# A change to a kernel

A Trainium2 kernel in Tile. Each change is traced through the code before it is run; then its result is given, and at the end why.

## The inputs

From the reference program:

~~~python
D_MODEL = 1024
BATCH = 1
SEQ = 256
DEPTH = 1
GRID_W = 64
D_MIX = D_MODEL
HEAD_DIM = 64
N_Q_HEADS = 8
N_KV_HEADS = 2
GQA_GROUP = N_Q_HEADS // N_KV_HEADS
ATTN_W = N_Q_HEADS * HEAD_DIM
KV_W = N_KV_HEADS * HEAD_DIM
LRU_W = D_MIX - ATTN_W
LRU_BLOCKS = 8
LRU_BW = LRU_W // LRU_BLOCKS
LRU_C = 8.0
CONV_W = 4
CONV_PAD_L = 2
ROPE_THETA = 10000.0
ROPE_HALF = HEAD_DIM // 2
Q_BLOCK = 128
N_EXPERTS = 32
TOP_K = 4
D_FF = D_MODEL
SWIGLU_ALPHA = 1.702
SWIGLU_LIMIT = 7.0
MOE_BLOCK = 256
NORM_EPS = 1e-5
IN_W = ATTN_W + 2 * KV_W + 2 * LRU_W
kernel_name = 'hybrid_attn_rglru_moe_encoder'
_drawn_inputs = setup_inputs
def setup_inputs(seed: int = 0) -> dict:
    key = jax.random.key(seed)
    ks = jax.random.split(key, 32)
    f32 = jnp.float32
    L = DEPTH
    def nrm(k, shape, fan_in):
        return jax.random.normal(k, shape, f32) * (fan_in ** -0.5)
    def gain(k, shape):
        return 1.0 + 0.05 * jax.random.normal(k, shape, f32)
    def bias(k, shape, s=0.01):
        return s * jax.random.normal(k, shape, f32)
    u = jax.random.uniform(ks[10], (L, 2, LRU_W), f32, minval=0.9, maxval=0.999)
    sgm = u ** (1.0 / LRU_C)
    lru_lam = jnp.log(sgm) - jnp.log1p(-sgm)
    return {
        'x': jax.random.normal(ks[0], (BATCH, SEQ, D_MODEL), f32),
        'norm1_g': gain(ks[1], (L, D_MODEL)),
        'w_in': nrm(ks[2], (L, D_MODEL, IN_W), D_MODEL),
        'q_norm_g': gain(ks[3], (L, HEAD_DIM)),
        'k_norm_g': gain(ks[4], (L, HEAD_DIM)),
        'conv_w': nrm(ks[5], (L, CONV_W, LRU_W), CONV_W),
        'conv_b': bias(ks[6], (L, LRU_W)),
        'lru_wa': nrm(ks[7], (L, 2, LRU_BLOCKS, LRU_BW, LRU_BW), LRU_BW),
        'lru_ba': bias(ks[8], (L, 2, LRU_W), 0.1),
        'lru_wi': nrm(ks[9], (L, 2, LRU_BLOCKS, LRU_BW, LRU_BW), LRU_BW),
        'lru_bi': bias(ks[11], (L, 2, LRU_W), 0.1),
        'lru_lam': lru_lam,
        'attn_out_g': gain(ks[12], (L, ATTN_W)),
        'lru_out_g': gain(ks[13], (L, LRU_W)),
        'w_out': nrm(ks[14], (L, D_MIX, D_MODEL), D_MIX),
        'norm2_g': gain(ks[15], (L, D_MODEL)),
        'w_router': nrm(ks[16], (L, D_MODEL, N_EXPERTS), D_MODEL),
        'b_router': bias(ks[17], (L, N_EXPERTS)),
        'w_gate': nrm(ks[18], (L, N_EXPERTS, D_MODEL, D_FF), D_MODEL),
        'b_gate': bias(ks[19], (L, N_EXPERTS, D_FF)),
        'w_up': nrm(ks[20], (L, N_EXPERTS, D_MODEL, D_FF), D_MODEL),
        'b_up': bias(ks[21], (L, N_EXPERTS, D_FF)),
        'w_down': nrm(ks[22], (L, N_EXPERTS, D_FF, D_MODEL), D_FF),
        'b_down': bias(ks[23], (L, N_EXPERTS, D_MODEL)),
        'final_g': gain(ks[24], (D_MODEL,)),
    }
def setup_inputs(seed=0):
    import zlib
    import numpy as np
    out = dict(_drawn_inputs(seed))
    spreads = {}
    factors = {'b_gate': 8.0, 'b_up': 23.963, 'b_down': 8.0}
    for name, (base, spread) in spreads.items():
        noise = np.random.default_rng([zlib.crc32(name.encode()), seed]).standard_normal(out[name].shape)
        drawn = base * np.exp(spread * noise) if base else spread * noise
        out[name] = __import__('jax').numpy.asarray(drawn.astype(out[name].dtype))
    for name, factor in factors.items():
        out[name] = (out[name] * factor).astype(out[name].dtype)
    return out
~~~

## The kernel

This version passes the check below. Parts that the changes do not touch are left out, as marked.

~~~python
import math
from contextlib import ExitStack
import numpy as np
import concourse.bass as bass
import concourse.tile as tile
from concourse import mybir
from concourse.masks import make_identity
F32 = mybir.dt.float32
BF = mybir.dt.bfloat16
I32 = mybir.dt.int32
F32R = mybir.dt.float32r
AF = mybir.ActivationFunctionType
OP = mybir.AluOpType
AX = mybir.AxisListType
PSUM = bass.MemoryType.PSUM
ET = mybir.EngineType
D = 1024
T = 256
NT = T // 128
KC = D // 128
NH = 8
NKV = 2
HD = 64
LW = 512
LC = LW // 128
E = 32
TOPK = 4
FF = 1024
# ... lines 29 to 56 left out
def bc(ap, shape):
    return ap.to_broadcast(shape)
def body(ctx, tc, A, out):
    nc = tc.nc
    V, S, G, PE = nc.vector, nc.scalar, nc.gpsimd, nc.tensor
    ring = ctx.enter_context(tc.tile_pool(name="ring", bufs=RING))
    cst = ctx.enter_context(tc.tile_pool(name="cst", bufs=1))
    ctx.enter_context(tc.manual_schedule())
    def slot(shape, dt=F32):
        return ring.tile(shape, dt, name="w", tag="w")
    prm = cst.tile([128, NCOL], F32, name="prm")
    nc.sync.dma_start(prm, A["pack_a"])
    x1 = cst.tile([128, NT, D], F32, name="x1")
    x_d = A["x"][0].rearrange("(t p) d -> p t d", p=128)
    for t in range(NT):
        nc.sync.dma_start(x1[:, t, :], x_d[:, t, :])
    w_in_d = A["w_in"][0].rearrange("(k p) n -> p k n", p=128)
    wi = {}
    def load_w_in(i, parts=1):
        wi[i] = slot([128, KC, 256])
        n = KC // parts
        for j in range(parts):
            nc.sync.dma_start(wi[i][:, j * n:(j + 1) * n, :], w_in_d[:, j * n:(j + 1) * n, i * 256:(i + 1) * 256])
    load_w_in(3, 2)
    load_w_in(4)
    wrb = cst.tile([128, KC + 1, E], F32, name="wrb")
    wr, br = wrb[:, 0:KC], wrb[:, KC]
    fgrow = cst.tile([KC, 128], F32, name="fgrow")
    scr = slot([128, NT, D])
    b3 = cst.tile([96, 2, FF], BF, name="b3")
# ... lines 87 to 93 left out
    V.memset(ones, 1.0)
    upper = cst.tile([128, 128], F32, name="upper")
    rstd2 = cst.tile([128, NT, 1], F32, name="rstd2")
    iota = cst.tile([128, 4, 64], F32, name="iota")
# ... lines 98 to 105 stand in the diff
        G.iota(iota, pattern=[[1, 256]], base=1, channel_multiplier=0, allow_small_or_imprecise_dtypes=True)
        G.tensor_tensor(e4, ident[0:96, 0:32], ident[0:96, 32:64], OP.add)
        G.tensor_tensor(emask, e4, ident[0:96, 64:96], OP.add)
        G.tensor_tensor(wr, wr, bc(pcols("norm2_g", KC)[:, :, None], [128, KC, E]), OP.mult)
    pos = cst.tile([128, NT, E], F32, name="pos")
    gates = cst.tile([128, NT, E], F32, name="gates")
    cnti = cst.tile([1, E], I32, name="cnti")
# ... lines 113 to 116 left out
    def rsqrt(pool, ss, n, scale, eps):
# ... lines 118 to 120 left out
        V.tensor_scalar(v, ss, scale, eps, op0=OP.mult, op1=OP.add)
        yi = y.bitcast(I32)
        V.tensor_scalar(yi, v.bitcast(I32), 1, None, op0=OP.logical_shift_right)
        V.tensor_tensor(yi, magic[:, :n], yi, OP.subtract)
        for _ in range(3):
            V.tensor_tensor(q, y, y, OP.mult)
            V.scalar_tensor_tensor(q, q, -0.5, v, op0=OP.mult, op1=OP.mult)
            V.scalar_tensor_tensor(y, q, 1.5, y, op0=OP.add, op1=OP.mult)
        return y
    w_out_d = A["w_out"][0].rearrange("(c k p) n -> c p k n", k=2, p=128)
    srcs = [A[n][0].rearrange("e (c k p) n -> e c p k n", k=2, p=128) for n in ("w_gate", "w_up", "w_down")]
    plan = [("o", 0, c) for c in (0, 1, 2, 3)] + [(m, e, c) for e in range(E) for m in range(3) for c in range(4)]
    loaded = {}
    def prefetch(n):
        for _ in range(n):
            m, e, c = plan.pop(0)
            s = slot([128, 2, D])
            nc.sync.dma_start(s, w_out_d[c] if m == "o" else srcs[m][e, c])
            loaded[m, e, c] = s
    def weights(m, e):
        while (m, e, 3) not in loaded:
            prefetch(1)
# ... lines 143 to 146 left out
    front(tc, ctx, A, g)
    experts(tc, A, out, g)
def front(tc, outer, A, g):
    nc = tc.nc
    V, S, G, PE = nc.vector, nc.scalar, nc.gpsimd, nc.tensor
    cst, slot, x1, wi = g["cst"], g["slot"], g["x1"], g["wi"]
# ... lines 153 to 159 stand in the diff
    with ExitStack() as ctx:
        fr = ctx.enter_context(tc.tile_pool(name="fr", bufs=1))
        pctx = ctx.enter_context(ExitStack())
        pp = pctx.enter_context(tc.tile_pool(name="pf", bufs=8, space=PSUM))
        def ps(shape, dt=F32):
            return pp.tile(shape, dt, name="ps", tag="ps")
        pw = ps([128, 128])
        for _ in range(14):
            PE.transpose(pw, ident, ident)
        pkb = fr.tile([128, 384 + 4 * LC * 64], F32, name="pkb")
        nc.sync.dma_start(pkb, A["pack_b"])
        rope = pkb[:, 0:256].rearrange("p (t c d) -> p t c d", t=NT, c=2)
        qkg = pkb[:, 256:384].rearrange("p (u d) -> p u d", u=2)
        wg = pkb[:, 384:].rearrange("p (k d c j) -> p k d c j", k=2, d=2, c=LC)
        load_w_in(2)
        load_w_in(0)
        ss1 = fr.tile([128, NT], F32, name="ss1")
        xT = slot([128, KC, T])
        xH = slot([128, KC, T], F32R)
        xL = slot([128, KC, T], F32R)
        S.activation(ss1, ones[:, 0:NT], AF.Square)
        lam = pcols("lru_lam", 8)
        cc = fr.tile([128, 8], F32, name="cc")
        cch = fr.tile([128, 8], F32, name="cch")
        e1 = fr.tile([128, 8], F32, name="e1")
        e2 = fr.tile([128, 8], F32, name="e2")
        e3 = fr.tile([128, 8], F32, name="e3")
        S.activation(e1, lam, AF.Abs)
        S.activation(e1, e1, AF.Exp, scale=-1.0)
        V.tensor_scalar(e2, e1, 2.0, None, op0=OP.add)
# ... lines 190 to 192 left out
        V.tensor_scalar(e3, e2, 1.0 / 17, 1.0 / 15, op0=OP.mult, op1=OP.add)
        for n in (13, 11, 9):
            V.tensor_tensor(e3, e3, e2, OP.mult)
            V.tensor_scalar(e3, e3, 1.0 / n, None, op0=OP.add)
# ... lines 197 to 203 stand in the diff
            r = []
            for kg in range(2):
                p = ps([128, 4, 128])
                for k in range(4):
                    kk = kg * 4 + k
                    PE.transpose(p[:, k, :], x1[:, t, kk * 128:(kk + 1) * 128], ident)
# ... lines 210 to 213 left out
        for i, p in enumerate(px):
            t, kg = i // 2, i % 2
            qd = (slice(None), slice(kg * 4, kg * 4 + 4), slice(t * 128, (t + 1) * 128))
            V.tensor_tensor(xT[qd], p, bc(pcols("norm1_g", 4, kg * 4)[:, :, None], [128, 4, 128]), OP.mult)
            S.activation(xH[qd], xT[qd], AF.Copy)
            G.tensor_tensor(xL[qd], xT[qd], xH[qd].bitcast(F32), OP.subtract)
        rstd1 = rsqrt(fr, ss1, NT, 1.0 / D, 1e-5)
        for n in (7, 5, 3, 1):
            V.tensor_tensor(e3, e3, e2, OP.mult)
            V.tensor_scalar(e3, e3, 1.0 / n, None, op0=OP.add)
        V.scalar_tensor_tensor(e3, e3, -8.0, e1, op0=OP.mult, op1=OP.mult)
        V.tensor_scalar(e2, lam, 0.0, 4.0, op0=OP.min, op1=OP.mult)
        V.tensor_tensor(cc, e3, e2, OP.add)
        V.tensor_scalar(cch, cc, 0.5, None, op0=OP.mult)
        hb = fr.tile([128, 16], F32, name="hb")
# ... lines 229 to 237 stand in the diff
        def proj_channel(i, h):
            p = ps([128, T])
            cs = slice(h * 128, (h + 1) * 128)
            if i not in wh:
                for k in range(KC):
                    PE.matmul(p, lhsT=wi[i][:, k, cs], rhs=xT[:, k, :], start=k == 0, stop=k == KC - 1)
# ... lines 244 to 247 left out
        def proj_high(p, i, h):
            cs = slice(h * 128, (h + 1) * 128)
            for k in range(KC):
                PE.matmul(p, lhsT=wh[i][:, k, cs], rhs=xH[:, k, :], start=k == 0, stop=False)
                PE.matmul(p, lhsT=wh[i][:, k, cs], rhs=xL[:, k, :], start=False, stop=False)
        def proj_low(p, i, h):
            cs = slice(h * 128, (h + 1) * 128)
            for k in range(KC):
                PE.matmul(p, lhsT=wl[i][:, k, cs], rhs=xH[:, k, :], start=False, stop=k == KC - 1)
        def conv_tap(c, p):
            V.tensor_tensor(xu[:, c, 2:2 + T], p, rbc, OP.mult)
            S.activation(xc[:, c, :], xu[:, c, 0:T], AF.Identity, scale=pcol("conv_w", c),
                         bias=pcol("conv_b", c))
        def conv_sum(c):
# ... lines 262 to 267 stand in the diff
            PE.matmul(pb[:, t, :], lhsT=bc(rstd1[:, t:t + 1], [128, 128]), rhs=ident, start=True, stop=True)
        split_high(4)
        split_low(4, G)
        S.activation(rbc, pb.rearrange("p a b -> p (a b)"), AF.Copy)
# ... lines 272 to 277 stand in the diff
            proj_high(p23[c], 4, c)
        for c in range(2):
# ... lines 280 to 296 stand in the diff
            G.tensor_tensor(tq[:, t], rope[:, t], bc(qkg[:, 0:1, :], [128, 2, HD]), OP.mult)
            G.tensor_tensor(rope[:, t], rope[:, t], bc(qkg[:, 1:2, :], [128, 2, HD]), OP.mult)
        tk = rope
        split_low(1, G)
        hq = slot([128, NT, 768])
        rr = scr[:, 0, 0:768].rearrange("p (u n) -> p u n", u=3)
        def proj_token(i):
            p = ps([128, NT, 256])
            for t in range(NT):
                ts = slice(t * 128, (t + 1) * 128)
                for k in range(KC):
                    PE.matmul(p[:, t, :], lhsT=xL[:, k, ts], rhs=wh[i][:, k, :], start=k == 0, stop=False)
                    PE.matmul(p[:, t, :], lhsT=xH[:, k, ts], rhs=wh[i][:, k, :], start=False, stop=False)
                for k in range(KC):
                    PE.matmul(p[:, t, :], lhsT=xH[:, k, ts], rhs=wl[i][:, k, :], start=False, stop=k == KC - 1)
            return p
        def head_ss(lo, n, dst):
            for t in range(NT):
                h = hq[:, t, lo:lo + n * HD]
# ... lines 316 to 348 stand in the diff
        split_high(6)
        split_low(6, G)
        for c in range(2, LC):
            for d in range(2):
                gates_act(c, d, gates_z(c, d))
# ... lines 354 to 360 stand in the diff
            kh = hq[:, t, 512:640].rearrange("p (h d) -> p h d", d=HD)
            V.tensor_tensor(kh, kh, bc(rk[:, t * 2:t * 2 + 2, None], [128, 2, HD]), OP.mult)
            a, b = rr[:, 1, 0:128], rr[:, 2, 0:128]
            for x_, u in ((a, 0), (b, 1)):
                V.tensor_tensor(x_.rearrange("p (h d) -> p h d", d=HD), kh, bc(tk[:, t, u:u + 1, :], [128, 2, HD]),
# ... lines 366 to 368 left out
            for u in range(2):
                o4 = kd[:, t, :, u].rearrange("p h (a f i) -> p h a f i", f=2, i=16)
                V.tensor_tensor(o4[..., 0, :], a4[..., 0, :], b4[..., 1, :], OP.subtract)
                V.tensor_tensor(o4[..., 1, :], a4[..., 1, :], b4[..., 0, :], OP.add)
        rp = scr[:, 1, 0:512].rearrange("p (u n) -> p u n", u=2)
        def rope_ss(t):
            h = hq[:, t, 256:512]
            V.tensor_tensor(rr[:, 0], h, h, OP.mult)
            V.tensor_reduce(ssq[:, t, 4:8], rr[:, 0].rearrange("p (h d) -> p h d", d=HD), axis=AX.X, op=OP.add)
        def rope_q(i, eng, t0=None):
            lo = i * 256
            w = rp if i == 0 else rr[:, 1:3]
            for t in range(NT) if t0 is None else (t0,):
                src = hq[:, t, lo:lo + 256].rearrange("p (h d) -> p h d", d=HD)
                a, b = w[:, 0], w[:, 1]
                for x_, u in ((a, 0), (b, 1)):
                    eng.tensor_tensor(x_.rearrange("p (h d) -> p h d", d=HD), src,
                                      bc(tq[:, t, u:u + 1, :], [128, 4, HD]), OP.mult)
# ... lines 387 to 389 left out
                eng.tensor_tensor(o4[:, :, 0, :], a4[:, :, 0, :], b4[:, :, 1, :], OP.subtract)
                eng.tensor_tensor(o4[:, :, 1, :], a4[:, :, 1, :], b4[:, :, 0, :], OP.add)
# ... lines 392 to 415 left out
        at = pkb[:, 384:896].rearrange("p (c q) -> p c q", c=LC)
# ... lines 417 to 421 left out
        def scores(t, v):
            pv = [ps([128, 2, T]) for _ in range(2)]
            for jj in range(2):
                for u in range(2):
                    sl = slice(u * 64, u * 64 + 64)
# ... lines 427 to 429 left out
        def score_exp(t, v, pv):
# ... lines 431 to 436 left out
            for h in range(4):
                hh = 4 * v + h
                S.activation(pb[:, 0, h, :], pv[h % 2][:, h // 2, :], AF.Exp, scale=f[:, h:h + 1],
                             bias=mx[:, t, hh:hh + 1], accum_out=sm[:, t, hh:hh + 1])
# ... lines 441 to 449 left out
        def p_trans(pb):
            pr = pb[:, 0]
            pT = pb[:, 1].rearrange("p h (kc q) -> p h kc q", kc=2)
            for hh in range(2):
                p = ps([128, 2, 2, 128])
# ... lines 455 to 457 left out
                S.activation(pT[:, 2 * hh:2 * hh + 2], p, AF.Copy)
        def attend(t, v, pb):
            if t not in pso:
                pso[t] = ps([128, 4, 128]) if t == 0 else pt_([128, 4, 128], "pu", 1)
# ... lines 462 to 469 left out
        def attend_end(t):
            po = pso[t]
            V.tensor_tensor(mT[:, 0:4, t * 128:(t + 1) * 128], po,
                            bc(pcols("attn_out_g", 4)[:, :, None], [128, 4, 128]), OP.mult)
            S.activation(at, po, AF.Square)
        def attend_sum():
            at1 = fr.tile([128, 128], F32, name="at1")
            V.tensor_reduce(at1, at.rearrange("p c q -> p q c"), axis=AX.X, op=OP.add)
            return at1
        def attend_ss(t, at1):
# ... lines 480 to 485 stand in the diff
                V.tensor_tensor(TI[:, d], TI[:, d], TH[:, d], OP.mult)
            else:
                G.tensor_tensor(TI[:, d], TI[:, d], TH[:, d], OP.mult)
                G.tensor_tensor(TH[:, d], AA[:, d], TI[:, d], OP.mult)
                G.tensor_tensor(TI[:, d], TI[:, d], TH[:, d], OP.add)
        def lru_scan(d):
            for c in range(LC):
                a, b, o = AA[:, d, c, :], TI[:, d, c, :], TH[:, d, c, :]
                if d == 1:
                    a, b, o = a[:, ::-1], b[:, ::-1], o[:, ::-1]
                V.tensor_tensor_scan(o, a, b, 0.0, op0=OP.mult, op1=OP.add)
        prefetch(2)
        pq = [proj_token(0), proj_token(1)]
        for t in range(NT):
            V.tensor_scalar(hq[:, t, 0:256], pq[0][:, t, :], rstd1[:, t:t + 1], None, op0=OP.mult)
        head_ss(0, 4, ssq[:, :, 0:4])
        rope_q(0, G)
        k_trans()
        gates_ti(2)
        gates_ti(3)
        for d in range(2):
            S.activation(TH[:, d], TH[:, d], AF.Sqrt, scale=-1.0)
        S.activation(e1, e1, AF.Tanh)
# ... lines 509 to 512 left out
        rq = rsqrt(fr, ssq.rearrange("p a b -> p (a b)"), NT * NH, 1.0 / HD, 1e-6)
        pg0 = [proj_channel(5, c) for c in range(2)]
        q_trans(0)
        ps00, ps01 = scores(0, 0), scores(0, 1)
        lru_mix(1)
# ... lines 518 to 527 stand in the diff
        normalize(0, 1, pb01)
        lru_scan(0)
        lru_scan(1)
        G.tensor_tensor(TH[:, 0], TH[:, 0], TH[:, 1], OP.add)
        gate_evac(1, pg1)
        p_trans(pb00)
        p_trans(pb01)
        gate_gelu(1, V)
        ps10 = scores(1, 0)
        attend(0, 0, pb00)
        attend(0, 1, pb01)
        ps11 = scores(1, 1)
        pb10 = score_exp(1, 0, ps10)
        attend_end(0)
        pb11 = score_exp(1, 1, ps11)
        at0 = attend_sum()
        V.scalar_tensor_tensor(gx, gt, 1.0, gx, op0=OP.add, op1=OP.mult)
        V.scalar_tensor_tensor(gx, TH[:, 0], 0.25, gx, op0=OP.mult, op1=OP.mult)
        for c in range(LC):
            S.activation(mT[:, LC + c, :], gx[:, c, :], AF.Copy, scale=pcol("lru_out_g", c))
# ... lines 548 to 556 stand in the diff
            for k in range(4):
                kk = half * 4 + k
                PE.matmul(p, lhsT=mT[:, kk, t * 128:(t + 1) * 128],
                          rhs=wo[kk // 2][:, kk % 2, d * 512:(d + 1) * 512], start=k == 0, stop=k == 3)
            return p
        def out_add(p, rs, t, d):
            xs = x1[:, t, d * 512:(d + 1) * 512]
            V.scalar_tensor_tensor(xs, p, rs, xs, op0=OP.mult, op1=OP.add)
# ... lines 565 to 579 stand in the diff
        pl_ = ps([128, NT])
        for t in range(NT):
            PE.matmul(pl_[:, t:t + 1], lhsT=gs1[:, t * 128:(t + 1) * 128], rhs=ones[:, 0:1], start=True, stop=True)
        V.tensor_copy(ssl, pl_)
# ... lines 584 to 599 stand in the diff
        def pt_(shape, tag="pt", bufs=2):
            return pe_.tile(shape, F32, name=tag, tag=tag, bufs=bufs)
        acc = [[pa_.tile([128, 512], F32, name=f"acc{t}{d}") for d in range(2)] for t in range(NT)]
        g["psum"].update(ps=pt_, acc=acc)
        def x2_trans(t, kg):
            p = pt_([128, 4, 128])
            for k in range(4):
                kk = kg * 4 + k
                PE.transpose(p[:, k, :], x1[:, t, kk * 128:(kk + 1) * 128], ident)
            return p
        def x2_evac(p, t, kg):
            V.tensor_copy(x2T[:, kg * 4:kg * 4 + 4, t * 128:(t + 1) * 128], p)
        def x2_rstd(t):
            S.activation(rstd2[:, t], ss2[:, t, 1:2], AF.Sqrt, scale=1.0 / D, bias=ss2[:, t, 0:1])
            V.reciprocal(rstd2[:, t], rstd2[:, t])
        lg = fr.tile([128, NT, E], F32, name="lg")
        m8 = fr.tile([128, NT, 8], F32, name="m8")
        sel = fr.tile([128, NT, E], F32, name="sel")
        eq = fr.tile([128, NT, E], F32, name="eq")
        pre = fr.tile([128, NT, E], F32, name="pre")
        need = fr.tile([128, NT, 1], F32, name="need")
        def logits(t, kg):
            for k in range(4 * kg, 4 * kg + 4):
                PE.matmul(pl[:, t, :], lhsT=x2T[:, k, t * 128:(t + 1) * 128], rhs=wr[:, k, :],
                          start=k == 0, stop=k == KC - 1)
        def choose(t):
            V.scalar_tensor_tensor(lg[:, t], pl[:, t], rstd2[:, t], br, op0=OP.mult, op1=OP.add)
            V.max(out=m8[:, t], in_=lg[:, t])
            thr = bc(m8[:, t, TOPK - 1:TOPK], [128, E])
            V.tensor_tensor(sel[:, t], lg[:, t], thr, OP.is_gt)
            V.tensor_tensor(eq[:, t], lg[:, t], thr, OP.is_equal)
            V.tensor_reduce(need[:, t], sel[:, t], axis=AX.X, op=OP.add)
            V.tensor_tensor_scan(pre[:, t], ones[:, 0:E], eq[:, t], need[:, t], op0=OP.mult, op1=OP.add)
            V.scalar_tensor_tensor(eq[:, t], pre[:, t], float(TOPK), eq[:, t], op0=OP.is_le, op1=OP.mult)
# ... lines 634 to 664 stand in the diff
        x2_sq(1, 1)
        logits(1, 0)
# ... lines 667 to 673 stand in the diff
        PE.matmul(pk[:, 1], lhsT=ones, rhs=sel[:, 0], start=True, stop=False)
        open_acc(0, 1)
        open_acc(1, 0)
        choose(1)
        PE.matmul(pk[:, 1], lhsT=upper, rhs=sel[:, 1], start=False, stop=True)
# ... lines 679 to 685 stand in the diff
        G.tensor_scalar(nm, m8[:, :, 0:1], -1.0, None, op0=OP.mult)
        for t in range(NT):
            S.activation(gates[:, t], lg[:, t], AF.Exp, bias=nm[:, t, :])
        G.tensor_tensor(gates, gates, sel, OP.mult)
def experts(tc, A, out, g):
    nc = tc.nc
    V, S, G, PE = nc.vector, nc.scalar, nc.gpsimd, nc.tensor
    slot, x1, pos, gates, rstd2 = g["slot"], g["x1"], g["pos"], g["gates"], g["rstd2"]
    ident, ones, iota, emask, b3, cnti = g["ident"], g["ones"], g["iota"], g["emask"], g["b3"], g["cnti"]
    pcols, rsqrt, weights = g["pcols"], g["rsqrt"], g["weights"]
    with ExitStack() as ctx:
# ... lines 697 to 714 stand in the diff
            p = ps([128, 512])
            for t in range(NT):
                for h in range(2):
                    PE.matmul(p[h * 64:h * 64 + 64, :], lhsT=sl[1][:, t, :], rhs=x1[:, t, h * 512:(h + 1) * 512],
                              start=t == 0, stop=t == NT - 1)
            xr = wk.tile([128, 512], F32, name="xr")
            S.activation(xr, p, AF.Copy)
            return xr
        def gather_trans(xr, dst):
            p = ps([128, 4, 2, 64])
            for c in range(4):
                PE.transpose(p[:, c].rearrange("p a b -> p (a b)"), xr[:, c * 128:(c + 1) * 128], ident)
            V.tensor_tensor(dst.rearrange("p (h c) s -> p c h s", h=2), p, n2, OP.mult)
        def ffn1(w, xT, e, which, tag="pu"):
            p = ps([128, 512], tag, 1)
            for h in range(2):
                PE.matmul(p[h * 64:h * 64 + 64, :], lhsT=bc(emask[:, e:e + 1], [96, 64]),
                          rhs=b3[:, which, h * 512:(h + 1) * 512], start=True, stop=False)
            for k in range(KC):
                for h in range(2):
                    PE.matmul(p[h * 64:h * 64 + 64, :], lhsT=xT[:, k, :],
                              rhs=w[k // 2][:, k % 2, h * 512:(h + 1) * 512], start=False, stop=k == KC - 1)
            return p
        def act_gate(p, gp):
            sg = wk.tile([128, 512], F32, name="sg", tag="sg")
            V.tensor_scalar(gp, p, LIMIT, None, op0=OP.min)
            S.activation(sg, gp, AF.Sigmoid, scale=ALPHA)
            V.tensor_tensor(gp, gp, sg, OP.mult)
        def act_up(p, gp):
            u = wk.tile([128, 512], F32, name="sg", tag="sg")
            V.tensor_scalar(u, p, LIMIT, -LIMIT, op0=OP.min, op1=OP.max)
            V.scalar_tensor_tensor(gp, u, 1.0, gp, op0=OP.add, op1=OP.mult)
# ... lines 747 to 760 left out
        def overflow(cnt, fn, b=1):
            with tc.If(cnt > 64 * b, preferred_fallthrough_block=False):
                fn(b)
                if b < 3:
                    overflow(cnt, fn, b + 1)
        def combine(e, sl):
            if e % 2 == 0:
                st["gd"] = wk.tile([128, NT, 2, 2, 64], F32, name="gd")
            for d in range(2):
                G.tensor_tensor(st["gd"][:, :, d, (e % 2) ^ d, :], sl[0], bc(gates[:, :, e:e + 1], [128, NT, 64]), OP.mult)
        def pair_weights():
            gd = st["gd"]
            p = ps([128, NT, 2, 128])
# ... lines 774 to 776 left out
            gT = wk.tile([128, NT, 2, 128], F32, name="gT")
            S.activation(gT, p, AF.Copy)
            return gT
        def add_b_down():
            bs = slot([E, D + T])
            bd, gts = bs[:, 0:D], bs[:, D:].rearrange("p (t q) -> p t q", t=NT)
            nc.gpsimd.dma_start(bd, A["b_down"][0])
            p = ps([E, NT, 128])
# ... lines 785 to 787 left out
            for t in range(NT):
                for d in range(2):
                    PE.matmul(acc[t][d], lhsT=gts[:, t, :], rhs=bd[:, d * 512:(d + 1) * 512], start=False, stop=False)
        st = {}
        gs = g["gs"]
        def gate_norm():
            V.tensor_reduce(gs, gates, axis=AX.X, op=OP.add)
            V.reciprocal(gs, gs)
            V.tensor_tensor(gates, gates, bc(gs, [128, NT, E]), OP.mult)
        def pair_scatter(gT, last):
# ... lines 798 to 817 stand in the diff
                p = ps([128, NT, 128])
                for t in range(NT):
                    PE.transpose(p[:, t, :], gdo[:, t].rearrange("p a b -> p (a b)"), ident)
                S.activation(gTo, p, AF.Copy)
                S.activation(go[b - 1], ffn2(wd, go[b - 1], 0), AF.Copy)
                for t in range(NT):
                    for d in range(2):
# ... lines 825 to 843 stand in the diff
            cnt = nc.values_load(cnti[:, e:e + 1], engines=(ET.PE, ET.DVE, ET.Activation), min_val=0, max_val=T)
# ... lines 845 to 855 stand in the diff
                gT = pair_weights()
            if not last:
                xr = gather(sl)
                combine(e + 1, sl)
            hT = wk.tile([128, 512], F32, name="hT")
            h_trans(gp, hT)
# ... lines 862 to 872 stand in the diff
                add_b_down()
# ... lines 874 to 880 stand in the diff
                    p = ps([128, 4, 128])
                    for c in range(4):
                        k = h * 4 + c
                        PE.matmul(p[:, c, :], lhsT=bc(ident[0:KC, k:k + 1], [KC, 128]), rhs=g["fgrow"],
# ... lines 885 to 891 stand in the diff
        for t in range(NT):
            for d in range(2):
                S.activation(dump[:, t, d * 512:(d + 1) * 512], acc[t][d], AF.Square, accum_out=ssf[:, t, d:d + 1])
            V.tensor_tensor(ssf[:, t, 0:1], ssf[:, t, 0:1], ssf[:, t, 1:2], OP.add)
            S.activation(ssf[:, t, 0:1], ssf[:, t, 0:1], AF.Sqrt, scale=1.0 / D, bias=g["eps"])
            V.reciprocal(ssf[:, t, 0:1], ssf[:, t, 0:1])
            for d in range(2):
                V.scalar_tensor_tensor(res[:, t, d * 512:(d + 1) * 512], acc[t][d], ssf[:, t, 0:1],
                                       fgb[:, d * 512:(d + 1) * 512], op0=OP.mult, op1=OP.mult)
            nc.sync.dma_start(o_d[t], res[:, t, :])
_INS = ["x", "w_in", "w_out", "w_gate", "b_gate", "w_up", "b_up", "w_down", "b_down", "final_g"]
def build(tc, A, out):
    with ExitStack() as ctx:
        body(ctx, tc, A, out)
def kernel(**inputs):
# ... lines 907 to 909 left out
    arrays, A = {}, {}
    src = {n: inputs[n] for n in _INS}
    src.update(packs(inputs))
    for name, a in src.items():
        a = np.ascontiguousarray(a)
        arrays[f"in_{name}_dram"] = a
        A[name] = nc.dram_tensor(f"in_{name}_dram", a.shape, mybir.dt.from_np(a.dtype), kind="ExternalInput").ap()
    out = nc.dram_tensor("out_0_dram", (1, T, D), F32, kind="ExternalOutput").ap()
    with tile.TileContext(nc) as tc:
        build(tc, A, out)
    r = _run(nc, [arrays], core_ids=[0])
    return r.results[0]["out_0_dram"]
~~~

## The check

Each version is built for the chip and then run in the instruction-level simulator with its race detector on. The run must end, and the outputs must be finite and agree with the reference within bounds. A version can fail by a data race, a semaphore race, a deadlock, NaN or inf, wrong values, a read of memory that it has not written, or a refusal by the build. The simulator fills memory that was never written with NaN and refuses most reads of bytes that still belong to an earlier tile. Tile gives a tile its slot at its first write; tiles of one tag take their slots in the order in which the code first writes them, while other ready work may be reordered; a deadlock over slots is found when the kernel is built.

## Change 1, to the kernel above

~~~diff
--- before.py
+++ after.py
@@ -98,8 +98,6 @@
     emask = cst.tile([96, E], BF, name="emask")
     e4 = cst.tile([96, E], F32, name="e4")
     def late_constants():
-        nc.sync.dma_start(fgrow, A["final_g"].rearrange("(n p) -> n p", p=128))
-        nc.sync.dma_start(wrb.rearrange("p a b -> p (a b)"), A["pack_c"])
         G.memset(upper, 1.0)
         G.affine_select(out=upper, in_=upper, pattern=[[1, 128]], compare_op=OP.is_gt, fill=0.0,
                         base=0, channel_multiplier=-1)
@@ -153,7 +151,7 @@
     ident, ones = g["ident"], g["ones"]
     pcol, pcols, rsqrt = g["pcol"], g["pcols"], g["rsqrt"]
     prefetch, weights = g["prefetch"], g["weights"]
-    load_w_in = g["load_w_in"]
+    load_w_in, A = g["load_w_in"], g["A"]
     scr, wr, br, b3 = g["scr"], g["wr"], g["br"], g["b3"]
     pos, gates, cnti, upper = g["pos"], g["gates"], g["cnti"], g["upper"]
     eps, rstd2 = g["eps"], g["rstd2"]
@@ -197,7 +195,7 @@
         for t in range(NT):
             S.activation(scr[:, t, :], x1[:, t, :], AF.Square, accum_out=ss1[:, t:t + 1])
         xu = fr.tile([128, LC, 260], F32, name="xu", tag="xu")
-        xc = fr.tile([128, LC, T], F32, name="xc")
+        xc = fr.tile([128, LC, T], F32, name="xc", tag="xc")
         G.memset(xu[:, :, 0:2], 0.0)
         G.memset(xu[:, :, 258:260], 0.0)
         def x_trans(t):
@@ -229,9 +227,12 @@
         V.tensor_scalar(hb, pcols("lru_ba", 16), 0.5, None, op0=OP.mult)
         rbc = fr.tile([128, T], F32, name="rbc")
         wh, wl = {}, {}
-        def split_high(i):
+        def split_high(i, eng=None):
             wh[i] = slot([128, KC, 256], F32R)
-            S.activation(wh[i], wi[i], AF.Copy)
+            if eng is None:
+                S.activation(wh[i], wi[i], AF.Copy)
+            else:
+                eng.tensor_copy(wh[i], wi[i])
         def split_low(i, eng):
             wl[i] = slot([128, KC, 256], F32R)
             eng.tensor_tensor(wl[i], wi[i], wh[i].bitcast(F32), OP.subtract)
@@ -262,6 +263,25 @@
             for j in range(1, 4):
                 V.scalar_tensor_tensor(xc[:, c, :], xu[:, c, j:j + T], pcol("conv_w", j * LC + c),
                                        xc[:, c, :], op0=OP.mult, op1=OP.add)
+        TH = slot([128, 2, LC, T])
+        TI = slot([128, 2, LC, T])
+        AA = slot([128, 2, LC, T])
+        def gates_z(c, d):
+            p = ps([128, 2, T])
+            for kd_ in range(2):
+                for n in range(2):
+                    sl = slice(n * 64, n * 64 + 64)
+                    PE.matmul(p[sl, kd_, :], lhsT=wg[sl, kd_, d, c, :], rhs=xc[sl, c, :], start=True, stop=True)
+            return p
+        def gates_act(c, d, p):
+            j = d * LC + c
+            S.activation(TH[:, d, c, :], p[:, 0, :], AF.Tanh, scale=0.5, bias=hb[:, j:j + 1])
+            S.activation(TI[:, d, c, :], p[:, 1, :], AF.Tanh, scale=0.5, bias=hb[:, 8 + j:9 + j])
+            S.activation(AA[:, d, c, :], TH[:, d, c, :], AF.Exp, scale=cc[:, j:j + 1], bias=cc[:, j:j + 1])
+            S.activation(TH[:, d, c, :], TH[:, d, c, :], AF.Tanh, scale=cch[:, j:j + 1], bias=cch[:, j:j + 1])
+        def gates_ti(c):
+            V.scalar_tensor_tensor(TI[:, :, c, :], TI[:, :, c, :], 1.0, bc(xc[:, c:c + 1, :], [128, 2, T]),
+                                   op0=OP.add, op1=OP.mult)
         p0 = proj_channel(3, 0)
         pb = ps([128, NT, 128])
         for t in range(NT):
@@ -272,6 +292,8 @@
         load_w_in(1)
         load_w_in(5)
         load_w_in(6)
+        nc.sync.dma_start(g["fgrow"], A["final_g"].rearrange("(n p) -> n p", p=128))
+        nc.sync.dma_start(g["wrb"].rearrange("p a b -> p (a b)"), A["pack_c"])
         p1 = proj_channel(3, 1)
         p23 = [ps([128, T]) for _ in range(2)]
         for c in range(2):
@@ -280,17 +302,20 @@
             proj_low(p23[c], 4, c)
         conv_tap(0, p0)
         conv_sum(0)
+        split_high(2)
+        split_low(2, G)
         conv_tap(1, p1)
         conv_sum(1)
-        split_high(2)
-        split_low(2, G)
+        split_high(0)
+        split_low(0, G)
         conv_tap(2, p23[0])
         conv_sum(2)
+        pz = [gates_z(c, d) for c in range(2) for d in range(2)]
+        gates_act(0, 0, pz[0])
         conv_tap(3, p23[1])
         conv_sum(3)
-        split_high(0)
-        split_low(0, G)
-        split_high(1)
+        gates_act(0, 1, pz[1])
+        split_high(1, V)
         tq = fr.tile([128, NT, 2, HD], F32, name="tq")
         G.tensor_scalar(qkg[:, 0, :], qkg[:, 0, :], HD ** -0.5, None, op0=OP.mult)
         for t in range(NT):
@@ -316,33 +341,11 @@
                 V.tensor_tensor(rr[:, 0, 0:n * HD], h, h, OP.mult)
                 V.tensor_reduce(dst[:, t], rr[:, 0, 0:n * HD].rearrange("p (h d) -> p h d", d=HD),
                                 axis=AX.X, op=OP.add)
-        TH = slot([128, 2, LC, T])
-        TI = slot([128, 2, LC, T])
-        AA = slot([128, 2, LC, T])
-        def gates_z(c, d):
-            p = ps([128, 2, T])
-            for kd_ in range(2):
-                for n in range(2):
-                    sl = slice(n * 64, n * 64 + 64)
-                    PE.matmul(p[sl, kd_, :], lhsT=wg[sl, kd_, d, c, :], rhs=xc[sl, c, :], start=True, stop=True)
-            return p
-        def gates_act(c, d, p):
-            j = d * LC + c
-            S.activation(TH[:, d, c, :], p[:, 0, :], AF.Tanh, scale=0.5, bias=hb[:, j:j + 1])
-            S.activation(TI[:, d, c, :], p[:, 1, :], AF.Tanh, scale=0.5, bias=hb[:, 8 + j:9 + j])
-            S.activation(AA[:, d, c, :], TH[:, d, c, :], AF.Exp, scale=cc[:, j:j + 1], bias=cc[:, j:j + 1])
-            S.activation(TH[:, d, c, :], TH[:, d, c, :], AF.Tanh, scale=cch[:, j:j + 1], bias=cch[:, j:j + 1])
-        def gates_ti(c):
-            V.scalar_tensor_tensor(TI[:, :, c, :], TI[:, :, c, :], 1.0, bc(xc[:, c:c + 1, :], [128, 2, T]),
-                                   op0=OP.add, op1=OP.mult)
-        pz = [gates_z(c, d) for c in range(2) for d in range(2)]
-        gates_act(0, 0, pz[0])
-        gates_act(0, 1, pz[1])
+        gates_act(1, 0, pz[2])
+        gates_act(1, 1, pz[3])
         split_high(5)
         gates_ti(0)
         split_low(5, V)
-        gates_act(1, 0, pz[2])
-        gates_act(1, 1, pz[3])
         pkv = proj_token(2)
         for t in range(NT):
             S.activation(hq[:, t, 512:768], pkv[:, t, :], AF.Copy, scale=rstd1[:, t:t + 1])
@@ -354,7 +357,7 @@
         gates_ti(1)
         ssk = fr.tile([128, NT, NKV], F32, name="ssk")
         ssq = fr.tile([128, NT, NH], F32, name="ssq")
-        kd = fr.tile([128, NT, NKV, 2, HD], F32, name="kd")
+        kd = fr.tile([128, NT, NKV, 2, HD], F32, name="kd", tag="kd")
         head_ss(512, NKV, ssk)
         rk = rsqrt(fr, ssk.rearrange("p a b -> p (a b)"), NT * NKV, 1.0 / HD, 1e-6)
         for t in range(NT):
@@ -480,6 +483,22 @@
             p = ps([128, 1]) if t == 0 else pt_([128, 1], "pg", 1)
             PE.matmul(p, lhsT=at1, rhs=ones[:, 0:1], start=True, stop=True)
             V.tensor_copy(ssa[:, t:t + 1], p)
+        bl = {}
+        def bias_load(h):
+            bl[h] = fr.tile([32, FF], F32, name="bl", tag=("xc", "xu")[h])
+            nc.gpsimd.dma_start(bl[h], A[("b_gate", "b_up")[h]][0])
+        def bias_split(h, i):
+            b = bl[h]
+            if i == 0:
+                S.activation(b3[0:32, h], b, AF.Copy)
+                G.tensor_tensor(b, b, b3[0:32, h], OP.subtract)
+            elif i == 1:
+                b2 = fr.tile([32, FF], BF, name="b2", tag="kd")
+                S.activation(b2, b, AF.Copy)
+                G.tensor_tensor(b, b, b2, OP.subtract)
+                S.activation(b3[32:64, h], b2, AF.Copy)
+            else:
+                S.activation(b3[64:96, h], b, AF.Copy)
         def lru_mix(d):
             if d == 0:
                 V.scalar_tensor_tensor(TH[:, d], AA[:, d], 1.0, TH[:, d], op0=OP.add, op1=OP.mult)
@@ -518,10 +537,10 @@
         pb00 = score_exp(0, 0, ps00)
         pb01 = score_exp(0, 1, ps01)
         q_trans(1)
-        prefetch(2)
         pg1 = [proj_channel(6, c) for c in range(2)]
         gate_evac(0, pg0)
         gate_gelu(0, G)
+        bias_load(0)
         g["late_constants"]()
         normalize(0, 0, pb00)
         lru_mix(0)
@@ -548,9 +567,9 @@
         S.activation(gt, gx, AF.Square)
         normalize(1, 0, pb10)
         normalize(1, 1, pb11)
+        bias_load(1)
         gs1 = fr.tile([128, T], F32, name="gs1")
         V.tensor_reduce(gs1, gt.rearrange("p c q -> p q c"), axis=AX.X, op=OP.add)
-        prefetch(4)
         wo = weights("o", 0)
         ssl = fr.tile([128, NT], F32, name="ssl")
         def out_proj(p, half, t, d):
@@ -565,15 +584,11 @@
         def rms(ss, n):
             S.activation(ss, ss, AF.Sqrt, scale=1.0 / n, bias=eps)
             V.reciprocal(ss, ss)
-        bl = slot([32, 2, FF])
-        nc.gpsimd.dma_start(bl[:, 0, :], A["b_gate"][0])
-        nc.gpsimd.dma_start(bl[:, 1, :], A["b_up"][0])
-        b2 = slot([32, 2, FF], BF)
-        x2T = slot([128, KC, T])
         ss2 = fr.tile([128, NT, 2], F32, name="ss2")
         pa0 = [out_proj(ps([128, 512]), 0, 0, d) for d in range(2)]
         attend_ss(0, at0)
         rms(ssa[:, 0:1], LW)
+        bias_split(0, 0)
         for d in range(2):
             out_add(pa0[d], ssa[:, 0:1], 0, d)
         pl0 = [out_proj(ps([128, 512]), 1, 0, d) for d in range(2)]
@@ -584,16 +599,17 @@
         rms(ssl, LW)
         p_trans(pb10)
         p_trans(pb11)
-        S.activation(b3[0:32], bl, AF.Copy)
-        G.tensor_tensor(bl, bl, b3[0:32], OP.subtract)
+        bias_split(0, 1)
         def x2_sq(t, d):
-            S.activation(scr[:, t, d * 512:(d + 1) * 512], x1[:, t, d * 512:(d + 1) * 512], AF.Square,
+            S.activation(pkb[:, 896:1408], x1[:, t, d * 512:(d + 1) * 512], AF.Square,
                          accum_out=ss2[:, t, d:d + 1])
-            if d == 0:
-                V.tensor_scalar(ss2[:, t, 0:1], ss2[:, t, 0:1], 1.0 / D, 1e-5, op0=OP.mult, op1=OP.add)
+        def x2_eps(t):
+            V.tensor_scalar(ss2[:, t, 0:1], ss2[:, t, 0:1], 1.0 / D, 1e-5, op0=OP.mult, op1=OP.add)
         for d in range(2):
             out_add(pl0[d], ssl[:, 0:1], 0, d)
             x2_sq(0, d)
+        x2_eps(0)
+        bias_split(1, 0)
         pctx.close()
         pa_ = outer.enter_context(tc.tile_pool(name="pa", bufs=1, space=PSUM))
         pe_ = outer.enter_context(tc.tile_pool(name="pe", bufs=1, space=PSUM))
@@ -634,31 +650,32 @@
             V.tensor_tensor(sel[:, t], sel[:, t], eq[:, t], OP.add)
         def open_acc(t, d):
             PE.matmul(acc[t][d], lhsT=ident, rhs=x1[:, t, d * 512:(d + 1) * 512], start=True, stop=False)
-        pl1 = out_proj(acc[0][0], 1, 1, 0)
+        pl1 = out_proj(acc[1][1], 1, 1, 0)
         out_add(pl1, ssl[:, 1:2], 1, 0)
         attend(1, 0, pb10)
         attend(1, 1, pb11)
         attend_end(1)
         x2_rstd(0)
         at1 = attend_sum()
-        S.activation(b2, bl, AF.Copy)
-        G.tensor_tensor(bl, bl, b2, OP.subtract)
-        S.activation(b3[32:64], b2, AF.Copy)
-        pl1 = out_proj(acc[0][1], 1, 1, 1)
+        bias_split(0, 2)
+        bias_split(1, 1)
+        pl1 = out_proj(acc[1][0], 1, 1, 1)
         out_add(pl1, ssl[:, 1:2], 1, 1)
         attend_ss(1, at1)
         rms(ssa[:, 1:2], LW)
+        x2T = slot([128, KC, T])
         for kg in range(2):
             x2_evac(x2_trans(0, kg), 0, kg)
-        pa1 = out_proj(acc[1][0], 0, 1, 0)
+        pa1 = out_proj(acc[0][1], 0, 1, 0)
         out_add(pa1, ssa[:, 1:2], 1, 0)
         x2_sq(1, 0)
-        S.activation(b3[64:96], bl, AF.Copy)
+        x2_eps(1)
+        bias_split(1, 2)
         pl = pt_([128, NT, E], "pg", 1)
         for kg in range(2):
             logits(0, kg)
         choose(0)
-        pa1 = out_proj(acc[1][1], 0, 1, 1)
+        pa1 = out_proj(acc[0][0], 0, 1, 1)
         px = x2_trans(1, 0)
         S.activation(x2T[:, 0:4, 128:256], px, AF.Copy)
         out_add(pa1, ssa[:, 1:2], 1, 1)
@@ -667,7 +684,7 @@
         px = x2_trans(1, 1)
         x2_evac(px, 1, 1)
         x2_rstd(1)
-        open_acc(0, 0)
+        open_acc(1, 1)
         logits(1, 1)
         pk = pt_([128, NT, E], "pu", 1)
         PE.matmul(pk[:, 0], lhsT=upper, rhs=sel[:, 0], start=True, stop=True)
@@ -679,7 +696,7 @@
         pc = pt_([1, E])
         for t in range(NT):
             PE.matmul(pc, lhsT=ones[:, 0:1], rhs=sel[:, t], start=t == 0, stop=t == NT - 1)
-        open_acc(1, 1)
+        open_acc(0, 0)
         V.scalar_tensor_tensor(pos, pk, 1.0, sel, op0=OP.add, op1=OP.mult)
         V.tensor_copy(cnti, pc)
         nm = fr.tile([128, NT, 1], F32, name="nm")
@@ -697,18 +714,20 @@
         wk = ctx.enter_context(tc.tile_pool(name="wk", bufs=1))
         ps, acc = g["psum"]["ps"], g["psum"]["acc"]
         go = [wk.tile([128, 512], F32, name=f"go{b}") for b in range(3)]
-        gTo = wk.tile([128, NT, 128], F32, name="gTo")
         Y = [wk.tile([128, 512], F32, name=f"Y{d}") for d in range(2)]
-        xo = [wk.tile([128, 512], F32, name="xo")] + Y
-        xo = [x_.rearrange("p (k s) -> p k s", k=KC) for x_ in xo]
+        xo = [wk.tile([128, 512], F32, name=f"xo{b}") for b in range(2)]
         n2 = bc(pcols("norm2_g", KC).rearrange("p (h c) -> p c h", h=2)[:, :, :, None], [128, 4, 2, 64])
         ssf = wk.tile([128, NT, 2], F32, name="ssf")
+        gTo = xo[0][:, 0:256].rearrange("p (t q) -> p t q", t=NT)
+        xo = [x_.rearrange("p (k s) -> p k s", k=KC) for x_ in xo]
         slo = wk.tile([128, NT, 64], F32, name="slo")
-        def select(e, b):
+        def select(e, b, scaled=True):
             sl = slo if b else wk.tile([128, NT, 64], F32, name="sl")
             V.tensor_tensor(sl, bc(iota[:, b:b + 1, :], [128, NT, 64]),
                             bc(pos[:, :, e:e + 1], [128, NT, 64]), OP.is_equal)
-            sr = wk.tile([128, NT, 64], F32, name="sro" if b else "sr")
+            if not scaled:
+                return sl
+            sr = slo if b else wk.tile([128, NT, 64], F32, name="sr")
             V.tensor_tensor(sr, sl, bc(rstd2, [128, NT, 64]), OP.mult)
             return sl, sr
         def gather(sl):
@@ -798,20 +817,23 @@
             for t in range(NT):
                 for d in range(2):
                     PE.matmul(acc[t][d], lhsT=gT[:, t, d, :], rhs=Y[d], start=False, stop=last)
-        def ov_gate(e, wg, i=None):
+        def ov_gate(e, wg):
             def fn(b):
-                x_ = xo[b - 1 if i is None else i]
+                x_ = xo[min(b, 2) - 1]
                 gather_trans(gather(select(e, b)), x_)
                 act_gate(ffn1(wg, x_, e, 0), go[b - 1])
             return fn
-        def ov_up(e, wu, i=None):
+        def ov_up(e, wu):
             def fn(b):
-                act_up(ffn1(wu, xo[b - 1 if i is None else i], e, 1), go[b - 1])
+                x_ = xo[min(b, 2) - 1]
+                if b > 1:
+                    gather_trans(gather(select(e, b)), x_)
+                act_up(ffn1(wu, x_, e, 1), go[b - 1])
                 h_trans(go[b - 1], go[b - 1])
             return fn
         def ov_out(e, wd):
             def fn(b):
-                sl = select(e, b)[0]
+                sl = select(e, b, False)
                 gdo = wk.tile([128, NT, 2, 64], F32, name="sg", tag="sg")
                 for u in range(2):
                     V.tensor_tensor(gdo[:, :, u, :], sl, bc(gates[:, :, e:e + 1], [128, NT, 64]), OP.mult)
@@ -825,19 +847,12 @@
                         hs = slice(d * 64, d * 64 + 64)
                         PE.matmul(acc[t][d], lhsT=gTo[hs, t, :], rhs=go[b - 1][hs, :], start=False, stop=False)
             return fn
-        def ov_all(e, wg, wu, wd):
-            def fn(b):
-                ov_gate(e, wg, 0)(b)
-                ov_up(e, wu, 0)(b)
-                ov_out(e, wd)(b)
-            return fn
         sl = select(0, 0)
         xT = wk.tile([128, KC, 64], F32, name="xT")
         gather_trans(gather(sl), xT)
         gate_norm()
         combine(0, sl)
         S.activation(ssf[:, 0, 0:1], gs[:, 0], AF.Sigmoid)
-        late = None
         for e in range(E):
             last = e == E - 1
             wg, wu, wd = weights(0, e), weights(1, e), weights(2, e)
@@ -845,11 +860,10 @@
             gp = wk.tile([128, 512], F32, name="gp")
             if not last:
                 sl = select(e + 1, 0)
-            if e == 0:
-                overflow(cnt, ov_all(e, wg, wu, wd))
+                overflow(cnt, ov_gate(e, wg))
             pg = ffn1(wg, xT, e, 0, "pg")
-            if late:
-                overflow(*late)
+            if not last:
+                overflow(cnt, ov_up(e, wu))
             act_gate(pg, gp)
             act_up(ffn1(wu, xT, e, 1), gp)
             if e % 2 == 1:
@@ -862,11 +876,10 @@
             if not last:
                 xT = wk.tile([128, KC, 64], F32, name="xT")
                 gather_trans(xr, xT)
-            if e > 0:
-                def ov_in(b, e=e, wg=wg, wu=wu):
-                    ov_gate(e, wg, 0)(b)
-                    ov_up(e, wu, 0)(b)
-                overflow(cnt, ov_in)
+                overflow(cnt, ov_out(e, wd))
+            else:
+                overflow(cnt, ov_gate(e, wg))
+                overflow(cnt, ov_up(e, wu))
             if e % 2 == 0 and e > 0:
                 pair_scatter(gT, False)
             if e == 2:
@@ -874,7 +887,6 @@
             py = ffn2(wd, hT, e % 2)
             for q in range(2):
                 S.activation(Y[q ^ (e % 2)][q * 64:q * 64 + 64, :], py[q * 64:q * 64 + 64, :], AF.Copy)
-            late = (cnt, ov_out(e, wd)) if e > 0 else None
             if e == E - 2:
                 fgb = slot([128, NT, D])[:, 0]
                 for h in range(2):
@@ -885,7 +897,7 @@
                                   start=True, stop=True)
                     V.tensor_copy(fgb[:, h * 512:(h + 1) * 512], p.rearrange("p a b -> p (a b)"))
         S.activation(ssf[:, 0, 0:1], gs[:, 0], AF.Sqrt)
-        overflow(*late)
+        overflow(cnt, ov_out(E - 1, wd))
         pair_scatter(gT, True)
         res, dump = slot([128, NT, D]), slot([128, NT, D])
         o_d = out[0].rearrange("(t p) d -> t p d", p=128)
~~~

### Trace

1. Hunks in order.
- Constants: the `fgrow` and `wrb` DMAs leave `late_constants` and are issued in `front` after `load_w_in(6)`, by `g["fgrow"]`, `g["wrb"]` and `g["A"]`.
- `xc` and `kd` get tags. `split_high` takes an engine.
- `TH`, `TI`, `AA` and the gates functions move up, and `pz`, `gates_act` and the splits are reordered.
- New `bias_load`/`bias_split` use tags `xc`, `xu` and `kd` in place of two ring slots.
- `prefetch(2)` and `prefetch(4)` are removed.
- `x2_sq` dumps into `pkb[:, 896:1408]`, and `x2_eps` is split out.
- `acc` tiles are permuted as scratch, `open_acc` is permuted, `x2T` is made later.
- Experts: `xo` becomes two own tiles, `gTo` a view of `xo[0]`, `sr` shares `slo` when b > 0. Overflow blocks run within expert e.

2. Names. Are `g["wrb"]` and `g["A"]` in `g`? Its construction is in the left-out lines 143 to 146, which the diff does not alter. Printed code already takes about thirty keys from `g`, `g["fgrow"]` among them, and those four lines also end `weights`, so a dictionary of all locals is plausible but not shown. An open point of the build.

3. Constant loads. `wr` is scaled by `G.tensor_tensor(wr, wr, ...)` in `late_constants`, called after `gate_gelu(0, G)`, long after the new DMA in code. `logits` and `choose` read `wr` and `br` later, `experts` reads `fgrow`. Every write precedes its reads in the traced order, and Tile supplies the waits.

4. `split_high(1, V)`: `eng.tensor_copy(wh[i], wi[i])`, SBUF F32 to SBUF F32R on VectorE. Legal? VectorE already writes F32R in `split_low(5, V)`. Does it round like the ScalarE copy? `split_low` subtracts whatever `wh` holds, so a rounded high part leaves the right remainder. The Trainium skill does not say how a VectorE copy rounds to float32r. A small risk stays.

5. Gates moved up. `gates_z(c, d)` for c = 0, 1 reads `xc[sl, c, :]`; `conv_sum(0)` and `conv_sum(1)` both precede `pz`. `gates_act` reads `hb`, `cc`, `cch`, all written above. PSUM: with eight `ps` buffers, live at `pz` are `p23[1]` and four gate tiles, five; `p0`, `p1`, `pb` have had their last reader. Matmuls with start and stop both true accumulate nothing, so clearing a bank's bits does no harm. `pz[2]` and `pz[3]` are held until after `split_low(1, G)`, before `proj_token(2)` takes one more. Eight suffice.

6. Ring order. Old first writes: wh0, wl0, wh1, wl1, TH, TI, AA, wh5, wl5. New: wh0, wl0, TH, TI, AA, wh1, wl1, wh5, wl5. Live at wl5 in the new order: scr, xH, xL, wi5, wi6, wh/wl of 2, 0, 1, 5, and TH, TI, AA: 5 + 8 + 3 = 16, the same set as before. At TH the set is smaller: scr, xH, xL, wi1, wi5, wi6, four split tiles, perhaps xT. No slot waits for a reader that stands behind it. Later two slots (`bl`, `b2`) vanish, and `weights("o", 0)` still loads the remaining two `o` chunks through its `while` loop. `x2T` is created after `wo` and first written by `x2_evac`; its next ring followers are weight DMAs on sync.

7. `bias_load(0)`, tag `xc`: [32, 1024] F32 is 4096 bytes, `xc` 4 × 256 × 4 = 4096. The last printed `xc` readers are `gates_ti(2)` and `gates_ti(3)`, ahead of it in code. Tag `kd`: 2 × 2 × 2 × 64 × 4 = 2048 bytes, `b2` 1024 × 2 = 2048; `k_trans` is earlier. The second `b2` waits for `S.activation(b3[32:64, h], b2)` of the first, earlier on ScalarE.

8. `bias_load(1)`, tag `xu`. The old code already wrote `tag="xu"`, so a left-out tile may share that slot; `gt` is a candidate. Its last reader, `V.tensor_reduce(gs1, gt...)`, stands just after the DMA in code. Does the GpSimd-queue DMA then deadlock? It would wait for a VectorE reduction whose printed input comes from `S.activation(gt, gx, AF.Square)`, ahead of the load. The VectorE work in between does not depend on any GpSimd instruction behind that DMA, as printed. It is a delay, not a cycle.

9. `bias_split`. h = 0: step 0 writes `b3[0:32, 0]` and subtracts, step 1 makes the middle part, step 2 the last; the calls come as (0,0), (0,1), (1,0), (0,2), (1,1), (1,2). Each half gets 0, 1, 2 in that order. All six precede `experts`, where `emask` contracts over all 96 partitions. Operands are in SBUF, where GpSimd can reach them.

10. `x2_sq` dump. `pkb` columns: `wg` starts at 384 and has 1024, ending at 1408; `at` is 384:896. The dump hits the second half of `wg`, last read by `gates_z(3, 1)`, well before. Left-out lines could view that range; none printed does. `x2_eps(0)` follows both squares of t = 0 and precedes `x2_rstd(0)`; `x2_eps(1)` follows `x2_sq(1, 0)` and precedes `x2_rstd(1)`.

11. Accumulators. Scratch order is acc[1][1], acc[1][0], acc[0][1], acc[0][0], each read by its `out_add` before `open_acc` restarts it. Opens: (1,1), (0,1), (1,0), (0,0), once each. `open_acc(1, 1)` reads x1[1, second half] after the last `out_add`. Each acc is a full 2 KiB bank, so `start=True` clears no neighbour, as the Trainium skill's PSUM page describes the zero region.

12. Overflow data, cnt = 200: b = 1, 2, 3. `ov_gate` leaves xo[0] = block 1, xo[1] = block 3, go[0..2]. Is block 2's input lost for `ov_up`? `if b > 1` gathers it again into xo[1], then block 3. `ov_out` writes `gTo` over xo[0], whose last reader, `ov_up` b = 1, is past. `select` multiplies `slo` in place; `gather` uses `sl[1]`, scaled; `ov_out` asks for unscaled and gets it. The next expert's `sl`/`sr` are untouched, because b > 0 uses `slo`.

13. Overflow placement. `pg` holds tag `pg` across `ov_up`, which uses `pu` and the default tag. `ov_out(e, wd)` runs before `ffn2(wd, ...)`, so wd is live, and adds with start False into open acc tiles. At e = 31 gate and up run late in the body and `ov_out(E - 1, wd)` before `pair_scatter(gT, True)`, which stops the group. The If bodies use VectorE, ScalarE and TensorE only, matching `engines=`. `Y` is no longer scribbled on: e = 0 writes its first halves, e = 1 the others, `pair_scatter` reads at e = 2.

14. Space. In `wk`, xo 2048 + gTo 1024 + sro 512 becomes 4096: +512 bytes. `RING` and `NCOL` are left out, so the total cannot be formed; growth is small.

15. Weighing. No certain fault was found. The riskiest new access is the `bl[1]` load into the `xu` slot, closed, if `gt` holds that slot, by the slot's release after `V.tensor_reduce(gs1, gt...)`, which nothing behind the load feeds. Remaining doubts are the unseen keys of `g`, the VectorE rounding copy and the 512 bytes. The forecast is that it passes.

Verdict before the run: it passes the check (chance of passing: 78 in 100).

### Result

The version passed the check.

## Why change 1 passed

A near version deadlocked:

~~~text
DeadlockException: Deadlock detected!
Tile w_1115 (needed by I-1121, InstTensorCopy from kernel.py::633) is waiting for a slot of tag 'w' (without tag= or offset=, a tile's tag is its name) of pool 'ring' (bufs=20); all of that tag's slots are held by w_1084, w_1086, w_1088, w_1106, w_1108, w_516, w_517, w_519, w_770, w_772, w_824, w_826, w_828, w_830, w_926, w_928, w_956, w_958, w_960, w_971.
If the tiles on a line above must be live at the same time, raise bufs= for their tag or give some of them another tag.
  line 933, in kernel: with tile.TileContext(nc) as tc:
~~~

From that version to this one (the hunks that bear on the fault; 3 others are left out):

~~~diff
--- before.py
+++ after.py
@@ -516,5 +516,4 @@
         prefetch(2)
         pq = [proj_token(0), proj_token(1)]
-        prefetch(2)
         for t in range(NT):
             V.tensor_scalar(hq[:, t, 0:256], pq[0][:, t, :], rstd1[:, t:t + 1], None, op0=OP.mult)
@@ -539,7 +538,5 @@
         pb01 = score_exp(0, 1, ps01)
         q_trans(1)
-        prefetch(2)
         pg1 = [proj_channel(6, c) for c in range(2)]
-        prefetch(4)
         gate_evac(0, pg0)
         gate_gelu(0, G)
@@ -560,5 +557,4 @@
         attend(0, 1, pb01)
         ps11 = scores(1, 1)
-        prefetch(2)
         pb10 = score_exp(1, 0, ps10)
         attend_end(0)
@@ -569,5 +565,4 @@
         for c in range(LC):
             S.activation(mT[:, LC + c, :], gx[:, c, :], AF.Copy, scale=pcol("lru_out_g", c))
-        prefetch(3)
         S.activation(gt, gx, AF.Square)
         normalize(1, 0, pb10)
@@ -576,5 +571,4 @@
         gs1 = fr.tile([128, T], F32, name="gs1")
         V.tensor_reduce(gs1, gt.rearrange("p c q -> p q c"), axis=AX.X, op=OP.add)
-        prefetch(1)
         wo = weights("o", 0)
         ssl = fr.tile([128, NT], F32, name="ssl")
@@ -661,5 +655,4 @@
         attend(1, 0, pb10)
         attend(1, 1, pb11)
-        prefetch(3)
         attend_end(1)
         x2_rstd(0)
@@ -669,5 +662,4 @@
         pl1 = out_proj(acc[1][0], 1, 1, 1)
         out_add(pl1, ssl[:, 1:2], 1, 1)
-        prefetch(2)
         attend_ss(1, at1)
         rms(ssa[:, 1:2], LW)
~~~

The place where the near version stopped is the first write of `x2T = slot([128, KC, T])`, one ring slot asked for while weight slots are held. The build's message gives 20 slots and stops an `InstTensorCopy` into a `w` tile. Counted through the hunk headers, the message's line 633 is the `V.tensor_copy` of `x2_evac`, so the starved tile is `x2T`.

In the near version the kept `prefetch(2)` and the removed calls ahead of `x2T` (2, 2, 4, 2, 3, 1, 3, 2) take 21 entries of `plan`: four `o` chunks and 17 expert chunks. The readers of those 17 stand in `experts`, behind `x2T`: its transposes feed `logits`, `choose` and `pos`. With three more live tiles the ring is full. Two are likely `wo[0]` and `wo[1]`, which `out_proj(acc[0][0], 0, 1, 1)` reads after `logits(0, kg)`; the third is not shown.

This version keeps one `prefetch(2)`, and `wo = weights("o", 0)` loads the other two chunks. No expert chunk is taken before `x2T`, so nothing in the ring waits for a reader in `experts`.

The rule comes from the check's text and the message: same-tag tiles take slots in code order, and a slot frees only after its readers.

The trace in hindsight. Step 6 decided it, and only in part: it counts 16 live tiles at `wl5`, notes that `bl` and `b2` vanish and that `weights("o", 0)` loads two chunks, but makes no count at `x2T`, where the near version stopped. Step 15 ranks the `bl[1]` load as riskiest; that was not where the neighbouring version broke. One detail of step 13 is false: by `Y[q ^ (e % 2)][q * 64:q * 64 + 64, :]`, e = 0 writes the first half of `Y[0]` and the second half of `Y[1]`, not the first halves of both; e = 1 writes the other two, so the step's conclusion stands. Recounted: 5 + 8 + 3 = 16; 2048 + 1024 + 512 = 3584 against 4096, so +512 bytes.

The pass settles the open doubts for the check: the keys of `g` in step 2, the VectorE copy to F32R in step 4, and the space in step 14. Steps 2, 8, 10 and 14 leaned on left-out lines. A simulator pass does not settle how the chip rounds that copy.

To carry over. When prefetches into a shared ring move or a tile's first write moves behind them, count at that first write how many slots hold data that still has a reader after it, and compare with the tag's `bufs`.
